# A change to a kernel

A Trainium2 kernel in Tile. Each change is traced through the code before it is run; then its result is given, and at the end why.

## The inputs

From the reference program:

~~~python
D_MODEL = 1024
BATCH = 1
SEQ = 1024
DEPTH = 1
GRID_W = 64
CTX_LEN = 256
ATT_HEADS = 16
ATT_KV_HEADS = 4
ATT_HEAD_DIM = 64
ATT_GROUP = ATT_HEADS // ATT_KV_HEADS
WINDOW = 128
ATT_BLOCK = 128
ROPE_BASE = 10000.0
ATT_SCALE = ATT_HEAD_DIM ** -0.5
ML_HEADS = 4
ML_QK_DIM = 128
ML_V_DIM = 256
ML_CHUNK = 128
D_FF = 2816
CONV_W = 3
EPS = 1e-6
NEG_INF = -1e30
ATT_Q_W = ATT_HEADS * ATT_HEAD_DIM
ATT_KV_W = ATT_KV_HEADS * ATT_HEAD_DIM
ML_QK_W = ML_HEADS * ML_QK_DIM
ML_V_W = ML_HEADS * ML_V_DIM
ML_GATE_W = 2 * 2 * ML_HEADS
IN_SPLITS = (ATT_Q_W, ATT_KV_W, ATT_KV_W, ML_QK_W, ML_QK_W, ML_V_W, ML_V_W, ML_GATE_W, D_MODEL, D_MODEL)
IN_W = ATT_Q_W + 2 * ATT_KV_W + 2 * ML_QK_W + 2 * ML_V_W + ML_GATE_W + 2 * D_MODEL
kernel_name = "hybrid_mlstm_swa_dit_layer"
_drawn_inputs = setup_inputs
def setup_inputs(seed: int = 0) -> dict:
    key = jax.random.key(seed)
    ks = jax.random.split(key, 24)
    f32 = jnp.float32
    def nrm(k, shape, scale):
        return jax.random.normal(k, shape, f32) * scale
    gate_offset = jnp.array([0.0, 3.0], f32).reshape(1, 1, 2, 1)
    return {
        "x": nrm(ks[0], (BATCH, SEQ, D_MODEL), 1.0),
        "c": nrm(ks[1], (BATCH, D_MODEL), 1.0),
        "ctx": nrm(ks[2], (BATCH, CTX_LEN, D_MODEL), 1.0),
        "c_ctx": nrm(ks[3], (D_MODEL,), 1.0),
        "w_mod": nrm(ks[4], (DEPTH, D_MODEL, 6 * D_MODEL), 0.5 * D_MODEL ** -0.5),
        "b_mod": nrm(ks[5], (DEPTH, 6 * D_MODEL), 0.02),
        "norm1_w": 1.0 + nrm(ks[6], (DEPTH, D_MODEL), 0.02),
        "w_in": nrm(ks[7], (DEPTH, D_MODEL, IN_W), D_MODEL ** -0.5),
        "q_norm_w": 1.0 + nrm(ks[8], (DEPTH, ATT_HEAD_DIM), 0.02),
        "k_norm_w": 1.0 + nrm(ks[9], (DEPTH, ATT_HEAD_DIM), 0.02),
        "attn_sink": nrm(ks[10], (DEPTH, ATT_HEADS), 0.5),
        "ml_gate_b": gate_offset + nrm(ks[11], (DEPTH, 2, 2, ML_HEADS), 0.3),
        "ml_norm_w": 1.0 + nrm(ks[12], (DEPTH, ML_V_W), 0.02),
        "w_branch_att": nrm(ks[13], (DEPTH, ATT_Q_W, D_MODEL), ATT_Q_W ** -0.5),
        "w_branch_ml": nrm(ks[14], (DEPTH, ML_V_W, D_MODEL), ML_V_W ** -0.5),
        "w_out": nrm(ks[15], (DEPTH, D_MODEL, D_MODEL), D_MODEL ** -0.5),
        "norm2_w": 1.0 + nrm(ks[16], (DEPTH, D_MODEL), 0.02),
        "w_up": nrm(ks[17], (DEPTH, D_MODEL, 2 * D_FF), D_MODEL ** -0.5),
        "conv_w": nrm(ks[18], (DEPTH, CONV_W, 2 * D_FF), CONV_W ** -0.5),
        "conv_b": nrm(ks[19], (DEPTH, 2 * D_FF), 0.02),
        "w_down": nrm(ks[20], (DEPTH, D_FF, D_MODEL), D_FF ** -0.5),
    }
def setup_inputs(seed=0):
    import zlib
    import numpy as np
    out = dict(_drawn_inputs(seed))
    spreads = {}
    factors = {'ctx': 4.151,
     'b_mod': 2.872,
     'norm1_w': 8.0,
     'q_norm_w': 8.0,
     'k_norm_w': 8.0,
     'attn_sink': 8.0,
     'ml_norm_w': 33.067,
     'norm2_w': 8.0,
     'conv_b': 8.0}
    for name, (base, spread) in spreads.items():
        noise = np.random.default_rng([zlib.crc32(name.encode()), seed]).standard_normal(out[name].shape)
        drawn = base * np.exp(spread * noise) if base else spread * noise
        out[name] = jnp.asarray(drawn.astype(out[name].dtype))
    for name, factor in factors.items():
        out[name] = (out[name] * factor).astype(out[name].dtype)
    return out
~~~

## The kernel

This version passes the check below. Parts that the changes do not touch are left out, as marked.

~~~python
import math
from contextlib import ExitStack
import concourse.bass as bass
import concourse.tile as tile
from concourse import mybir
from concourse._compat import with_exitstack
F32 = mybir.dt.float32
F32R = mybir.dt.float32r
AF = mybir.ActivationFunctionType
ALU = mybir.AluOpType
AX = mybir.AxisListType
PSUM = bass.MemoryType.PSUM
DRAM = bass.MemoryType.DRAM
P = 128
D = 1024
L = 1024
NCTX = 256
NT = NCTX + L
KT = D // P
NB = L // P
NCB = NCTX // P
# ... lines 22 to 30 left out
NFC = DFF // P
# ... lines 32 to 37 left out
def split_from(nc, hi, lo, src, eng="v"):
    copy_act(nc, hi, src)
    (nc.vector if eng == "v" else nc.gpsimd).tensor_tensor(lo, src, hi.bitcast(F32), op=ALU.subtract)
class Weights:
    def __init__(self, nc, tc, ctx, width, bufs, raw_bufs, name):
# ... lines 43 to 48 left out
        self.lp = ctx.enter_context(tc.tile_pool(name=f"{name}_l", bufs=bufs, reuse_waits="tile"))
    def pair(self, src, n, block=None):
        nc = self.nc
        self.n += 1
        i = self.n
        if block is None:
            raw = self.rp.tile([P, 2, self.W], F32, tag="raw", name=f"{self.name}r{i}")[:, :, :n]
        else:
            raw = block(f"{self.name}b{i}")[:, : 2 * n].rearrange("p (k c) -> p k c", k=2)
        nc.sync.dma_start(raw, src)
        h = self.hp.tile([P, 2, self.W], F32R, tag="h", name=f"{self.name}h{i}")[:, :, :n]
        lo = self.lp.tile([P, 2, self.W], F32R, tag="l", name=f"{self.name}l{i}")[:, :, :n]
        split_from(nc, h, lo, raw)
        return h, lo
    def load(self, src, n, block=None):
        out = []
        for k2 in range(KT // 2):
            h, lo = self.pair(src[:, 2 * k2 : 2 * k2 + 2, :], n, block)
            for j in range(2):
                out.append((h[:, j], lo[:, j]))
        return out
def mm3(nc, ps, lhs, rhs, ls, rs, start=True, stop=True):
# ... lines 71 to 80 left out
def layer_kernel(ctx: ExitStack, tc: tile.TileContext, A: dict, out: bass.AP, dbg=None):
    nc = tc.nc
    dbg = dbg or {}
    cp = ctx.enter_context(tc.tile_pool(name="cp", bufs=1, reuse_waits="tile"))
    dr = ctx.enter_context(tc.tile_pool(name="dr", bufs=1, space=DRAM, reuse_waits="tile"))
    ident = cp.tile([P, P], F32, name="ident")
    nc.sync.dma_start(ident, A["ident"])
# ... lines 88 to 95 left out
    mods = cp.tile([P, 4, KT], F32, name="mods")
    m2 = cp.tile([P, 3, KT], F32, name="m2")
    g_d = [dr.tile([1, D], F32, name=f"g{i}_d") for i in range(2)]
    sil = cp.tile([P, KT, 2], F32, name="sil")
    psx = ExitStack()
    ps1 = psx.enter_context(tc.tile_pool(name="ps_mm", bufs=2, space=PSUM, reuse_waits="tile"))
    pst = psx.enter_context(tc.tile_pool(name="ps_tp", bufs=3, space=PSUM, reuse_waits="tile"))
# ... lines 103 to 106 left out
    hH = [hp.tile([P, L], F32R, name=f"hH{k}") for k in range(KT)]
    hL = [hp.tile([P, L], F32R, name=f"hL{k}") for k in range(KT)]
    hT = list(zip(hH, hL))
    gtile = hp.tile([P, NBLK, 16], F32, name="gtile")
    gb = hp.tile([P, 16], F32, name="gb")
    def mm_tile(name):
        return ps1.tile([P, 512], F32, tag="mm", name=name)
    def fl_tile(name):
        return ps1.tile([P, 512], F32, tag="fl", name=name, bufs=1)
    def tp_tile(name):
        return pst.tile([P, 512], F32, tag="tp", name=name)
    def s_tile(name):
        return pss.tile([P, 1024], F32, tag="s", name=name)
    kx_d = dr.tile([NCB, P, MLH * DQK], F32, name="kx_d")
    vx_d = dr.tile([NCB, P, MLH * DV], F32, name="vx_d")
    E = Ctx()
    E.__dict__.update(
        nc=nc, tc=tc, A=A, ident=ident, expo=expo, vecT=vecT, mods=mods, m2=m2, g_d=g_d, wmod={}, hT=hT, gtile=gtile, gb=gb, dr=dr, out=out,
        attT_d=attT_d, mlT_d=mlT_d, sga_d=sga_d, sgm_d=sgm_d, kx_d=kx_d, vx_d=vx_d, sil3=sil, sil=sil[:, :, 0], dbg=dbg,
        mm_tile=mm_tile, fl_tile=fl_tile, tp_tile=tp_tile, s_tile=s_tile, psx_s=psx_s,
    )
    E.wts = Weights(nc, tc, ph1, 400, 5, 2, "w1")
    with ExitStack() as st:
        at = attention_setup(E, st)
        stage_startup(E, at)
        if "hT" in dbg:
            for k in range(KT):
                nc.sync.dma_start(dbg["hT"][0, k * P : (k + 1) * P], hH[k].bitcast(F32))
                nc.sync.dma_start(dbg["hT"][1, k * P : (k + 1) * P], hL[k].bitcast(F32))
        if dbg.get("stop") != "hT":
            stage_attention(E, st, at)
# ... lines 138 to 142 left out
    if dbg.get("stop") in ("hT", "att"):
# ... lines 144 to 157 left out
def dump(nc, tc, src, dst):
    with tc.tile_pool(name="dump", bufs=2, reuse_waits="tile") as dp:
# ... lines 160 to 163 left out
def mod_product(E, pool, n):
    nc, (i, k) = E.nc, divmod(n, KT)
    q, o = i // 2, i % 2 * 4
    if k == 0:
        E.macc = pool.tile([P, 512], F32, tag="macc", name=f"macc{i}", bufs=1)
    ws, bufs = E.wmod, 1 if q < 3 else 3
    for m in range(n, min(n + bufs, 48 if q < 3 else 64)):
        if m not in ws:
            ws[m] = pool.tile([P, 512], F32, tag="wmod", name=f"wmb{m}", bufs=bufs)
            nc.sync.dma_start(ws[m], E.A["w_modB"][m // KT][:, m % KT])
    w = ws.pop(n)
    if k == 0:
        nc.vector.tensor_scalar(E.macc, w, E.sil[:, 0:1], None, op0=ALU.mult)
    else:
        nc.vector.scalar_tensor_tensor(E.macc, w, E.sil[:, k : k + 1], E.macc, op0=ALU.mult, op1=ALU.add)
    if k < KT - 1:
        return
    ps = E.tp_tile(f"ms{i}")
    for j in range(4):
        nc.tensor.matmul(ps[:, j : j + 1], E.macc[:, j * P : (j + 1) * P], E.expo[:, 0:1], start=True, stop=True)
    b0 = 32 + (2 + q) * KT + o
    nc.vector.scalar_tensor_tensor(
        E.m2[:, q % 3, o : o + 4], ps[:, :4], -2.0, E.vecT[:, b0 : b0 + 4], op0=ALU.mult, op1=ALU.add
    )
    if i in (1, 7):
        pg = E.tp_tile(f"gT{q}")
        nc.tensor.transpose(pg[:KT, :P], E.m2[:, 0], E.ident)
        row = pool.tile([P, 512], F32, tag="wmod", name=f"grow{q}", bufs=bufs)[:KT, :P]
        nc.vector.tensor_copy(row, pg[:KT, :P])
        nc.sync.dma_start(E.g_d[q // 3].rearrange("o (k c) -> (o k) c", c=P), row)
def attention_setup(E, st):
    nc, tc, A = E.nc, E.tc, E.A
    ap = st.enter_context(tc.tile_pool(name="at1", bufs=1, reuse_waits="tile"))
    at = Ctx()
    maskA = ap.tile([P, 640], F32, name="maskA")
    mask7 = ap.tile([P, 512], F32, name="mask7")
    nsink = ap.tile([P, 16], F32, name="nsink")
    sink = ap.tile([P, 16], F32, name="sink")
    qw = ap.tile([P, 2, HD], F32, name="qw")
    TA = [ap.tile([P, NB, HD], F32, name=f"TA{i}") for i in range(2)]
    TB = [ap.tile([P, NB, HD], F32, name=f"TB{i}") for i in range(2)]
    def constants():
        nc.sync.dma_start(qw[:, 0], A["q_norm_w"].to_broadcast([P, HD]))
        nc.sync.dma_start(qw[:, 1], A["k_norm_w"].to_broadcast([P, HD]))
    def tables(cs):
        nc.sync.dma_start(cs, A["rope"].rearrange("(b p) c -> p b c", p=P))
        nc.sync.dma_start(sink, A["sink"].to_broadcast([P, 16]))
        nc.sync.dma_start(E.gb, A["gate_b"].to_broadcast([P, 16]))
        nc.sync.dma_start(maskA, A["maskA"])
        nc.sync.dma_start(mask7, A["mask7"])
        nc.gpsimd.tensor_scalar(nsink, sink, -1.0, 1.0, op0=ALU.mult, op1=ALU.mult)
        cosb, sinb = cs[:, :, 0:32], cs[:, :, 32:64]
        for i in range(2):
            w1 = qw[:, i, None, 0:32].to_broadcast([P, NB, 32])
            w2 = qw[:, i, None, 32:64].to_broadcast([P, NB, 32])
            nc.gpsimd.tensor_tensor(TA[i][:, :, 0:32], cosb, w1, op=ALU.mult)
            nc.gpsimd.tensor_tensor(TA[i][:, :, 32:64], cosb, w2, op=ALU.mult)
            nc.vector.scalar_tensor_tensor(TB[i][:, :, 0:32], sinb, -1.0, w2, op0=ALU.mult, op1=ALU.mult)
            nc.gpsimd.tensor_tensor(TB[i][:, :, 32:64], sinb, w1, op=ALU.mult)
    KcA = ap.tile([P, NKV, NCTX], F32R, name="KcA")
    KcB = ap.tile([P, NKV, NCTX], F32R, name="KcB")
    Vc = ap.tile([P, NCB, NKV, P], F32R, name="Vc")
    at.__dict__.update(maskA=maskA, mask7=mask7, nsink=nsink, sink=sink, qw=qw, TA=TA, TB=TB, KcA=KcA, KcB=KcB, Vc=Vc, constants=constants, tables=tables)
    return at
def stage_startup(E, at):
    nc, tc, A, ident, expo, vecT, mods = E.nc, E.tc, E.A, E.ident, E.expo, E.vecT, E.mods
    mm_tile, tp_tile, s_tile, wts = E.mm_tile, E.tp_tile, E.s_tile, E.wts
    H = KT // 2
    with ExitStack() as st:
        sp = st.enter_context(tc.tile_pool(name="st1", bufs=1, reuse_waits="tile"))
        wp = st.enter_context(tc.tile_pool(name="stw", bufs=2, reuse_waits="tile"))
        xp = st.enter_context(tc.tile_pool(name="stx", bufs=11, reuse_waits="tile"))
        def block(name):
            return xp.tile([P, D], F32, tag="x", name=name)
        rows = sp.tile([P, 2, P], F32, name="vrows")
        nc.sync.dma_start(rows, A["vecs"].rearrange("(a p) c -> p a c", p=P))
        pv = tp_tile("pv")
        for a in range(2):
            nc.tensor.transpose(pv[:, a * P : (a + 1) * P], rows[:, a], ident)
        nc.vector.tensor_copy(vecT, pv[:, :256])
        sil = E.sil3
        nc.scalar.activation(
            sil.rearrange("p k c -> p c k"), vecT[:, 0:16].rearrange("p (c k) -> p c k", c=2), AF.Silu
        )
        ss = sp.tile([P, NBLK], F32, name="ss")
        rs = sp.tile([P, NBLK], F32, name="rs")
        def load(i):
            t = block(f"x{i}")
            src = A["ctx"][i * P : (i + 1) * P] if i < NCB else A["x"][(i - NCB) * P : (i - NCB + 1) * P]
            nc.sync.dma_start(t, src)
            return t
        def norm(i, t):
            junk = wp.tile([P, D], F32, tag="junk", name=f"xj{i}", bufs=1)
            nc.scalar.activation(junk, t, AF.Square, accum_out=ss[:, i : i + 1])
# ... lines 258 to 273 stand in the diff
                nc.vector.tensor_tensor(mods[:, 2 + c, ks], pTv[:, 0, c], bT[:, 0, ks], op=ALU.add)
                nc.vector.scalar_tensor_tensor(mods[:, c, ks], pTv[:, 1, c], 1.0, bT[:, 1, ks], op0=ALU.add, op1=ALU.add)
                nc.vector.tensor_tensor(mods[:, c, ks], mods[:, c, ks], vecT[:, 16 + H * i : 16 + H * i + H], op=ALU.mult)
        def modulated(c, k, hi, lo, src, nm):
            w = hi.shape[1]
            f = sp.tile([P, 512], F32, tag="hf", name=f"hf{nm}", bufs=3)[:, :w]
            nc.scalar.activation(f, src, AF.Identity, bias=mods[:, 2 + c, k : k + 1], scale=mods[:, c, k : k + 1])
            split_from(nc, hi, lo, f)
        hc = [[sp.tile([P, NCTX], F32R, name=f"hc{x}{k}") for x in "HL"] for k in range(KT)]
        xc = []
        def turn_context(k2):
            pt = tp_tile(f"xct{k2}")
            for j in range(2):
                for c in range(NCB):
                    k = 2 * k2 + j
                    nc.tensor.transpose(
                        pt[:, (2 * j + c) * P : (2 * j + c + 1) * P], xc[c][:, k * P : (k + 1) * P], ident
                    )
            return pt
        def context(k2, pt):
# ... lines 294 to 321 stand in the diff
            kh = kk[:, : 2 * w].rearrange("p (h r d) -> p h r d", r=2, d=HD)
            kv = kf.rearrange("p (h d) -> p h d", d=HD)
            for r in range(2):
                copy_act(nc, kh[:, :, r].bitcast(F32R), kv)
            kl = wp.tile([P, 512], F32, tag="kl", name=f"kl{name}", bufs=1)
            kl4 = kl[:, : 2 * w].rearrange("p (h r d) -> p h r d", r=2, d=HD)
            for r in range(2):
                nc.vector.tensor_tensor(kl4[:, :, r].bitcast(F32R), kv, kh[:, :, r], op=ALU.subtract)
            return kk, kl
        def both(ps, w, n, ks):
            for k in ks:
                for c in range(NCB):
                    mm3(nc, ps[c][:, :n], hc[k : k + 2], w[k : k + 2], sl(c * P, P), sl(0, n), k == 0, k == KT - 2)
        X = {}
        def latent(t, k):
            pt = tp_tile(f"xt{t}_{k}")
            for c in range(4):
                nc.tensor.transpose(pt[:, c * P : (c + 1) * P], X[4 * t + c][:, k * P : (k + 1) * P], ident)
            hi, lo = E.hT[k]
            ts = sl(t * 512, 512)
            modulated(0, k, hi[:, ts], lo[:, ts], pt, f"{t}_{k}")
        pieces = [(t, k) for t in range(2) for k in range(KT)]
        def latents(n):
            for _ in range(min(n, len(pieces))):
                t, k = pieces.pop(0)
                if k == 0:
# ... lines 348 to 361 stand in the diff
            nc.vector.tensor_tensor(at.Vc[:, c, :, HD:P], pv, at.Vc[:, c, :, 0:HD].bitcast(F32), op=ALU.subtract)
        def context_keys():
            for c in range(NCB):
                ps = pkc[c]
                sq = wp.tile([P, 256], F32, tag="sq", name=f"sqc{c}", bufs=1)
                nc.scalar.activation(sq, ps[:, :256], AF.Square)
                rstd = wp.tile([P, 4], F32, tag="ssc", name=f"ssc{c}", bufs=2)
                nc.vector.tensor_reduce(rstd, sq.rearrange("p (h d) -> p h d", d=HD), axis=AX.X, op=ALU.add)
                nc.gpsimd.tensor_scalar(rstd, rstd, 1.0 / HD, EPS, op0=ALU.mult, op1=ALU.add)
                nc.gpsimd.tensor_tensor(rstd, rstd, expo[:, :4], op=ALU.pow)
                kf = wp.tile([P, 256], F32, tag="qf", name=f"kcf{c}", bufs=2)
                kv4 = kf.rearrange("p (h d) -> p h d", d=HD)
                nc.vector.tensor_tensor(
                    kv4, ps[:, :256].rearrange("p (h d) -> p h d", d=HD), rstd[:, :, None].to_broadcast([P, NKV, HD]), op=ALU.mult
                )
                nc.vector.tensor_tensor(kv4, kv4, at.qw[:, 1, None, :].to_broadcast([P, NKV, HD]), op=ALU.mult)
                kk, kl = k_stack(kf, NKV, f"c{c}")
                for src, dst in ((kk, at.KcA), (kl, at.KcB)):
                    pt = tp_tile(f"kct{c}")
                    for h in range(NKV):
                        nc.tensor.transpose(pt[:, h * P : (h + 1) * P], src[:, h * P : (h + 1) * P], ident)
                    copy_act(nc, dst[:, :, c * P : (c + 1) * P], pt.rearrange("p (h t) -> p h t", h=NKV))
        cs = sp.tile([P, NB, HD], F32, name="cs")
        for i in range(4):
            if i % 2:
                ps2 = s_tile(f"cx{i}")
                pcx = [ps2[:, c * 512 : (c + 1) * 512] for c in range(NCB)]
            else:
                pcx = [mm_tile(f"cx{i}_{c}") for c in range(NCB)]
            w = []
            for k in range(0, KT, 2):
                h, lo = wts.pair(A["w_cx"][i][:, k : k + 2, :], 388, block)
                w += [(h[:, j], lo[:, j]) for j in range(2)]
                both(pcx, w + [None] * (KT - len(w)), 388, (k,))
                latents(1)
                if i == 1 and k < 4:
                    for c in range(2 * k, 2 * k + 4, 2):
                        X[4 + c // 2] = load(NCB + 4 + c // 2)
            if i == 2:
                at.tables(cs)
            if i == 0:
                context_keys()
            for c in range(NCB):
                ps = pcx[c]
                kvx = wp.tile([P, 388], F32, tag="kvx", name=f"kvx{i}_{c}", bufs=3)
                a, z = i * 388, (i + 1) * 388
                mk, mv = min(max(512 - a, 0), 388), min(1536 - a, 388)
                if mk > 0:
                    copy_act(nc, kvx[:, :mk], ps[:, :mk], scale=DQK ** -0.5)
                    nc.sync.dma_start(E.kx_d[c][:, a : a + mk], kvx[:, :mk])
                if mk < mv:
                    nc.vector.tensor_copy(kvx[:, mk:mv], ps[:, mk:mv])
                    nc.sync.dma_start(E.vx_d[c][:, a + mk - 512 : a + mv - 512], kvx[:, mk:mv])
                if mv < 388:
                    nc.vector.tensor_tensor(E.gtile[:, c], ps[:, mv:388], E.gb, op=ALU.add)
def stage_attention(E, st, at):
    nc, tc, A, ident, expo, hT, wts, vecT = E.nc, E.tc, E.A, E.ident, E.expo, E.hT, E.wts, E.vecT
    mm_tile, tp_tile, s_tile, attT_d = E.mm_tile, E.tp_tile, E.s_tile, E.attT_d
    maskA, mask7, nsink, sink, TA, TB = at.maskA, at.mask7, at.nsink, at.sink, at.TA, at.TB
    KcA, KcB, Vc = at.KcA, at.KcB, at.Vc
    kp = st.enter_context(tc.tile_pool(name="atk", bufs=2, reuse_waits="tile"))
    wp = st.enter_context(tc.tile_pool(name="atw", bufs=2, reuse_waits="tile"))
    pp = st.enter_context(tc.tile_pool(name="atp", bufs=4, reuse_waits="tile"))
    fp = st.enter_context(tc.tile_pool(name="atf", bufs=2, reuse_waits="tile"))
    dp = st.enter_context(tc.tile_pool(name="atm", bufs=1, reuse_waits="tile"))
    G = {}
    S1, S2, S3, S4 = {}, {}, {}, {}
    def proj(g, b):
        if b == 0:
            G[g] = dict(
                w=wts.load(A["w_att0"] if g == 0 else A["w_att"][g - 1], 400 if g == 0 else 384),
                KA=kp.tile([P, L], F32R, tag="KA", name=f"KA{g}"),
                KB=kp.tile([P, L], F32R, tag="KB", name=f"KB{g}"),
                V=kp.tile([P, NB, P], F32R, tag="V", name=f"V{g}"),
            )
        n = f"{g}_{b}"
        ps = mm_tile(f"pq{n}")
        wn = 400 if g == 0 else 384
        mm3(nc, ps[:, :wn], hT, G[g]["w"], sl(b * P, P), sl(0, wn))
        if g == 0:
            nc.vector.tensor_tensor(E.gtile[:, NCB + b], ps[:, 384:400], E.gb, op=ALU.add)
# ... lines 443 to 454 left out
        for i, (o, nh) in enumerate(((0, 4), (256, 1))):
# ... lines 456 to 466 left out
    def stacks(g, b):
# ... lines 468 to 471 left out
        pt = tp_tile(f"qt{n}")
        for i in range(2):
            nc.tensor.transpose(pt[:, i * P : (i + 1) * P], qf[:, i * P : (i + 1) * P], ident)
        nc.tensor.transpose(pt[:, 256:384], kf.rearrange("p r d -> p (r d)"), ident)
        QT = wp.tile([P, 512], F32R, tag="QT", name=f"QT{n}", bufs=3)
        Q4 = QT.rearrange("p (i r t) -> p r i t", i=2, r=2)
        pq = pt[:, 0:256].rearrange("p (i t) -> p i t", i=2)
        halves = slice(0, HD), slice(HD, P)
        for r in range(2):
            hi, lo = halves[r], halves[1 - r]
            copy_act(nc, Q4[hi, r], pq[hi])
            nc.vector.tensor_tensor(Q4[lo, r], pq[hi], Q4[hi, r].bitcast(F32), op=ALU.subtract)
        ts = sl(b * P, P)
        copy_act(nc, G[g]["KA"][:, ts], pt[:, 256:384])
        nc.vector.tensor_tensor(G[g]["KB"][:, ts], pt[:, 256:384], G[g]["KA"][:, ts].bitcast(F32), op=ALU.subtract)
        S2[(g, b)] = (QT, ss)
    def scores(g, b):
# ... lines 489 to 492 left out
        W = nl + NCTX
# ... lines 494 to 498 left out
        for h in range(4):
            ps = s_tile(f"s{n}_{h}")
# ... lines 501 to 505 left out
            pm = pp.tile([P, 640], F32, tag="P", name=f"P{n}_{h}", bufs=8)
            hh = 4 * g + h
            nc.vector.tensor_tensor_reduce(
                pm[:, :W], ps[:, off : off + W], mask[:, :W], scale=ss[:, h : h + 1], scalar=nsink[:, hh : hh + 1],
                op0=ALU.add, op1=ALU.min, accum_out=st4[:, h : h + 1],
            )
            nc.scalar.activation(
                pm[:, :W], pm[:, :W], AF.Exp, bias=st4[:, h : h + 1], scale=-1.0, accum_out=st4[:, 4 + h : 5 + h]
            )
            Ps.append(pm)
# ... lines 516 to 522 left out
    def pv(g, b):
        n = f"{g}_{b}"
        Ps, b0, b1 = S3.pop((g, b))
        nk = b1 - b0 + NCB
        po = mm_tile(f"po{n}")
# ... lines 528 to 533 left out
        for kb in range(nk):
            pt = tp_tile(f"pt{n}_{kb}")
            for h in range(4):
                nc.tensor.transpose(pt[:, h * P : (h + 1) * P], Ps[h][:, kb * P : (kb + 1) * P], ident)
            ph = pp.tile([P, 512], F32R, tag="ph", name=f"ph{n}_{kb}", bufs=3)
            plo = pp.tile([P, 512], F32R, tag="pl", name=f"pl{n}_{kb}", bufs=3)
            split_from(nc, ph, plo, pt)
            parts.append((ph, plo))
# ... lines 542 to 553 left out
    def filler(n):
        c, t = n // 2, n % 2
        if t == 0:
            fh = fp.tile([P, KT, P], F32R, tag="fh", name=f"fh{c}")
            fl = fp.tile([P, KT, P], F32R, tag="fl", name=f"fl{c}")
            for i in range(2):
                raw = wts.rp.tile([P, 2, 400], F32, tag="raw", name=f"fr{c}_{i}").rearrange("p a b -> p (a b)")
                raw = raw[:, :512].rearrange("p (k c) -> p k c", c=P)
                nc.sync.dma_start(raw, A["w_g"][c][:, 4 * i : 4 * i + 4, :])
                split_from(nc, fh[:, 4 * i : 4 * i + 4], fl[:, 4 * i : 4 * i + 4], raw)
            FW[c] = [(fh[:, k], fl[:, k]) for k in range(KT)]
        ps = E.fl_tile(f"g{c}_{t}")
        mm3(nc, ps, FW[c], hT, sl(0, P), sl(t * 512, 512))
# ... lines 567 to 585 left out
def stage_mlstm(E, st):
    nc, tc, A, ident, expo, hT, wts, dr = E.nc, E.tc, E.A, E.ident, E.expo, E.hT, E.wts, E.dr
    mm_tile, tp_tile, s_tile, mlT_d, gtile = E.mm_tile, E.tp_tile, E.s_tile, E.mlT_d, E.gtile
# ... lines 589 to 606 left out
    H = {}
    def orders(h):
        f = list(range(NBLK))
        bk = [1, 0] + list(range(NBLK - 1, NCB - 1, -1))
        return [(0, f), (1, bk)] if h % 2 == 0 else [(1, bk), (0, f)]
    def v_tiles(h, j, src):
# ... lines 613 to 616 left out
        split_from(nc, vh[:, 0:DV], vl[:, 0:DV], src)
        return vh, vl
    def proj_kv(h):
        w = wts.load(A["w_ml"][h], 384)
        ks, vs = [None] * NBLK, [None] * NBLK
        for j in orders(h)[0][1]:
            k = kp.tile([P, DQK], F32, tag="k", name=f"k{h}_{j}")
            if j < NCB:
# ... lines 625 to 628 left out
            else:
                ps = mm_tile(f"kv{h}_{j}")
                mm3(nc, ps[:, :384], hT, w, sl((j - NCB) * P, P), sl(0, 384))
# ... lines 632 to 634 left out
        H[h] = dict(k=ks, V=vs)
    def proj_q(h):
        w = wts.load(A["w_mlqo"][h], 384)
        H[h]["wqo"] = w
        qT = []
        for t in range(2):
            ps = mm_tile(f"q{h}_{t}")
            mm3(nc, ps, w, hT, sl(0, DQK), sl(t * 512, 512))
            qh, ql = b512(f"qh{h}_{t}"), b512(f"ql{h}_{t}")
            split_from(nc, qh, ql, ps)
            qT.append((qh, ql))
        H[h]["qT"] = qT
    def trans_k(h):
        kT = []
        for t in range(2):
            pt = tp_tile(f"kT{h}_{t}")
            for c in range(4):
                nc.tensor.transpose(pt[:, c * P : (c + 1) * P], H[h]["k"][NCB + 4 * t + c], ident)
            kh, kl = b512(f"kh{h}_{t}"), b512(f"kl{h}_{t}")
            split_from(nc, kh, kl, pt)
            kT.append((kh, kl))
        H[h]["kT"] = kT
    def proj_o(h):
        w = H[h]["wqo"]
        sgs = [rp.tile([P, 4, DV], F32, tag="sg", name=f"sg{h}_{t}", bufs=2) for t in range(2)]
        for cc in range(NB) if h % 2 else range(NB - 1, -1, -1):
            ps = mm_tile(f"mo{h}_{cc}")
            mm3(nc, ps[:, :DV], hT, w, sl(cc * P, P), sl(DQK, DV))
            fn = AF.Sigmoid if h == MLH - 1 else AF.Copy
            nc.scalar.activation(sgs[cc // 4][:, cc % 4], ps[:, :DV], fn)
        H[h]["sg"] = sgs
    GC = {}
    def gate_math():
        with ExitStack() as s2:
            gp = s2.enter_context(tc.tile_pool(name="gt", bufs=1, reuse_waits="tile"))
# ... lines 670 to 691 left out
            def place(dst, src_of):
# ... lines 693 to 696 left out
                nc.vector.tensor_copy(b3[:, :, 1::-1], src_of(1, 0, NCB))
                nc.vector.tensor_copy(b3[:, :, NBLK - 1 : NCB - 1 : -1], src_of(1, NCB, NBLK))
# ... lines 699 to 701 left out
            def to_rows(src, name):
                pt = tp_tile(f"gT{name}")
                nc.tensor.transpose(pt[:, :P], src, ident)
                o = t128(name)
                nc.vector.tensor_copy(o[0:64], pt[0:64, :P])
                nc.vector.tensor_copy(o[64:128], pt[64:128, P - 1 :: -1] if False else pt[64:128, 0:P][:, ::-1])
# ... lines 708 to 714 left out
            pr = tp_tile("grow")
            nc.tensor.transpose(pr[0:1, 0:P], b[:, P - 1 : P], ident)
            nc.tensor.transpose(pr[0:1, P : 2 * P], ml[:, P - 1 : P], ident)
            row = gp.tile([1, 3 * P], F32, name="grow_s")
            nc.vector.tensor_copy(row[:, 0 : 2 * P], pr[0:1, 0 : 2 * P])
            mrow = gp.tile([1, P], F32, name="gmrow")
            nc.vector.memset(mrow, 0.0)
            sc = gp.tile([1, 16], F32, name="gsc")
            for d in range(2):
                for h in range(4):
# ... lines 725 to 729 left out
                    nc.vector.tensor_copy(mrow[:, o + 1 : o + NBLK], sc[:, 0 : NBLK - 1])
            pc = tp_tile("gcol")
            nc.tensor.matmul(pc[:, 0:1], mrow, ones[0:1, 0:1], start=True, stop=True)
# ... lines 733 to 745 left out
            nc.vector.tensor_scalar(dg, ident, wI[:, P - 1 : P], None, op0=ALU.mult)
            pd = tp_tile("gdec")
# ... lines 748 to 759 left out
            pcs = tp_tile("gcols")
            for i, (nm, src) in enumerate((("g", g), ("wI", wI), ("wK", wK), ("em", em))):
                nc.tensor.transpose(pcs[:, i * P : (i + 1) * P], nat(src, f"gn{nm}"), ident)
                cols[nm] = i * P
            call = mp.tile([P, 512], F32, name="gcall")
            nc.vector.tensor_copy(call, pcs)
            GC.update(u_d=u_d, dec=dec, col=lambda nm, r: call[:, cols[nm] + r : cols[nm] + r + 1])
    def rowidx(d, h, c):
        if d == 0:
            j = c
        else:
            j = (NCB - 1 - c) if c < NCB else NCB + (NBLK - 1 - c)
        return d * 64 + h * NBLK + j
    def core(h):
        hd = H[h]
# ... lines 775 to 778 left out
        for t in range(2):
            pS = mm_tile(f"S{h}_{t}")
            for c in range(4):
                mm3(nc, pS[:, c * P : (c + 1) * P], [kT[t]], [qT[t]], sl(c * P, P), sl(c * P, P))
            for d in range(2):
                u = wp.tile([P, 4, P], F32, tag="ub", name=f"ub{h}_{t}_{d}", bufs=2)
                tt = t if d == 0 else 1 - t
                r0 = d * 64 + h * NBLK + NCB + 4 * tt
# ... lines 787 to 792 left out
                for c in range(4):
                    r = rowidx(d, h, NCB + 4 * t + c)
# ... lines 795 to 798 left out
                split_from(nc, sh, slo, Dm)
# ... lines 800 to 803 left out
        def update(d, i, c):
            r = rowidx(d, h, c)
            nm = f"{h}_{d}_{i}"
            kh = wp.tile([P, DQK], F32R, tag="kwh", name=f"kwh{nm}", bufs=3)
            kl = wp.tile([P, DQK], F32R, tag="kwl", name=f"kwl{nm}", bufs=3)
# ... lines 809 to 811 left out
            pd = psd.tile([P, 512], F32, tag="d", name=f"dC{nm}")
            mm3(nc, pd[:, :DVA], [(kh, kl)], [VA[c]], sl(0, P), sl(0, DVA))
            if i == 0:
                Cs[d] = wp.tile([P, DVA], F32, tag=f"C{d}", name=f"C{nm}", bufs=1)
# ... lines 816 to 820 left out
            if i >= NCB - 1:
                ch = wp.tile([P, DVA], F32R, tag=f"CH{d}", name=f"CH{nm}", bufs=3)
                cl = wp.tile([P, DVA], F32R, tag=f"CL{d}", name=f"CL{nm}", bufs=3)
                split_from(nc, ch, cl, Cs[d])
                CHL[d][i + 1] = (ch, cl)
        def output(d, i, c, first):
            r = rowidx(d, h, c)
            nm = f"{h}_{d}_{i}"
            cc = c - NCB
            t, o = cc // 4, (cc % 4) * P
            ps = tp_tile(f"o{nm}")
            mm3(nc, ps[:, :DVA], [SD[d][t]], [VA[c]], sl(o, P), sl(0, DVA))
            pi = tp_tile(f"i{nm}")
            mm3(nc, pi[:, :DVA], [qT[t]], [CHL[d].pop(i)], sl(o, P), sl(0, DVA))
            num = wp.tile([P, 260], F32, tag="num", name=f"nm{nm}", bufs=3)
# ... lines 836 to 848 left out
        for i in range(NBLK):
# ... lines 850 to 852 left out
            if i >= NCB:
# ... lines 854 to 859 left out
    def readout(h):
        hf, sgs = H[h]["hf"], H[h]["sg"]
# ... lines 862 to 873 left out
    def turn(h):
        hf = H[h]["hf"]
        for t in halves(h):
            for v in range(2):
                pt = tp_tile(f"mt{h}_{t}_{v}")
                for c in range(4):
                    nc.tensor.transpose(pt[:, c * P : (c + 1) * P], hf[:, 4 * t + c, v * P : (v + 1) * P], ident)
                o = rp.tile([P, 512], F32, tag="mo", name=f"mo{h}_{t}_{v}", bufs=2)
                nc.scalar.activation(o, pt, AF.Copy, scale=mlw[:, 2 * h + v : 2 * h + v + 1])
# ... lines 883 to 900 left out
def stage_tail(E, st):
    nc, tc, A, ident, expo, vecT, dr, out, dbg = E.nc, E.tc, E.A, E.ident, E.expo, E.vecT, E.dr, E.out, E.dbg
    attT_d, mlT_d, sga_d, sgm_d = E.attT_d, E.mlT_d, E.sga_d, E.sgm_d
    mm_tile, tp_tile, s_tile = E.mm_tile, E.tp_tile, E.s_tile
# ... lines 905 to 910 left out
    xts.append(left("xt6", 8))
# ... lines 912 to 916 left out
    def load_w(src, nm, gate=None):
        out = []
        for k4 in range(2):
            raw = rawp.tile([P, 4, 512], F32, tag="raw", name=f"{nm}r{k4}")
            for k2 in range(2):
                E.lastw = nc.sync.dma_start(raw[:, 2 * k2 : 2 * k2 + 2], src[:, 4 * k4 + 2 * k2 : 4 * k4 + 2 * k2 + 2, :])
            for k2 in range(2):
                if gate is not None:
                    two = raw[:, 2 * k2 : 2 * k2 + 2]
                    nc.vector.tensor_tensor(two, two, gate[:, None, :].to_broadcast([P, 2, 512]), op=ALU.mult)
                h, lo = op4(f"{nm}h{k4}_{k2}"), op4(f"{nm}l{k4}_{k2}")
                split_from(nc, h, lo, raw[:, 2 * k2 : 2 * k2 + 2].rearrange("p k c -> p (k c)"))
                for j in range(2):
                    out.append((h[:, j * 512 : (j + 1) * 512], lo[:, j * 512 : (j + 1) * 512]))
# ... lines 931 to 934 left out
    gp = sM.enter_context(tc.tile_pool(name="tlg", bufs=1, reuse_waits="tile"))
# ... lines 936 to 941 left out
    def load_T(src, nm, pools, ts=(0, 1), r=None):
        r = r or [[], []]
        for t in ts:
            for k in range(KT):
                if nm == "aT" and t == 0 and k >= 4:
                    if k % 2 == 0:
                        two = op4(f"{nm}r{k}_{t}", F32)
                    raw = two[:, k % 2 * 512 : k % 2 * 512 + 512]
                else:
                    raw = op2(f"{nm}r{k}_{t}", F32)
                E.last = nc.sync.dma_start(raw, src[k * P : (k + 1) * P, t * 512 : (t + 1) * 512])
                hl = [x512(f"{nm}{x}{k}_{t}", pool=pools[t][k // 4]) for x in "hl"]
                split_from(nc, hl[0], hl[1], raw)
                r[t].append(hl)
# ... lines 956 to 959 left out
    tiles = [(n, t, c) for n in range(2) for t in range(2) for c in range(4)]
# ... lines 961 to 964 left out
    def ahead(pool, src, tag, nm, bufs):
        got, todo = {}, list(range(16))
        def take(i):
            while todo and todo[0] <= i + 3:
                j = todo.pop(0)
                got[j] = pool.tile([P, 512], F32, tag=tag, name=f"{nm}{j}", bufs=bufs)
# ... lines 971 to 980 left out
    def ml_load(q):
        if q in range(16):
            raws[q] = op2(f"mTr{q}", F32)
            nc.sync.dma_start(raws[q], mlT_d[q % KT * P : (q % KT + 1) * P, q // KT * 512 : (q // KT + 1) * 512])
    def ml_split(q):
        if q in raws:
            hl = [x512(f"mT{x}{q}", pool=3 + q // 4) for x in "hl"]
            split_from(nc, *hl, raws[q])
            mT[q // KT].append(hl)
    for i, (n, t, c) in enumerate(tiles):
# ... lines 991 to 994 left out
        ps = mm_tile(f"ya{i}")
# ... lines 996 to 1003 left out
        if i == 11:
            with tc.issue_after(sto.ins):
                wm = load_w(A["w_bm"][0], "wbm0")
    def norm_factors():
        nc.vector.scalar_tensor_tensor(m2[:, 1], m2[:, 1], 1.0, vecT[:, V_N2 : V_N2 + KT], op0=ALU.add, op1=ALU.mult)
        nc.vector.tensor_scalar(m2[:, 1], m2[:, 1], float(D) ** 0.5, None, op0=ALU.mult)
    w = wm
# ... lines 1011 to 1014 left out
    yT = [[None] * KT, [None] * KT]
    gate, first = ahead(gp, sgm_d, "sg", "sgm", 6), ahead(mp, y1_d, "y1", "y1", 4)
    for i, (n, t, c) in enumerate(tiles):
# ... lines 1018 to 1020 left out
        ps = mm_tile(f"ym{i}")
# ... lines 1022 to 1026 left out
        split_from(nc, yh, yl, sg)
# ... lines 1028 to 1037 left out
    def project(n, b, w):
        ps = mm_tile(f"op{n}_{b}")
        mm3(nc, ps, yT[b // 4], w, sl((b % 4) * P, P), sl(0, 512))
        half = acc[b][:, n * 512 : (n + 1) * 512]
        nc.vector.tensor_tensor(half, ps, half, op=ALU.add)
# ... lines 1043 to 1053 left out
    H = KT // 2
    B = {}
    homes = dict(b11=5, b21=6, t2=4, t1=0, b22=1, t3=2, t4=3)
    def put(m, k, src, s=slice(0, 512)):
        if B.setdefault(m, [None] * H)[k] is None:
            B[m][k] = [x512(f"{m}{x}{k}", pool=homes[m]) for x in "hl"]
        split_from(nc, *[o[:, s] for o in B[m][k]], src)
    def affine(f, pt, k):
        nc.scalar.activation(f, pt, AF.Identity, bias=m2[:, 0, k : k + 1], scale=m2[:, 1, k : k + 1])
    def raw0(k):
        return acc[k // 2][:, (k % 2) * 512 : (k % 2 + 1) * 512]
    def first_half(k0):
        for k in range(k0, k0 + H):
            pt = tp_tile(f"x2t{k}")
            for c in range(4):
                nc.tensor.transpose(pt[:, c * P : (c + 1) * P], xs[c][k // 4][:, (k % 4) * P : (k % 4 + 1) * P], ident)
            affine(raw0(k), pt, k)
            put("b11" if k < H else "b21", k % H, raw0(k))
    RAW, t2r = [[], []], g1b.rearrange("p (k t) -> p k t", k=H)
    cols = slice(0, 256), slice(256, 512)
    sub = lambda o, a, b: nc.vector.tensor_tensor(o, a, b, op=ALU.subtract)
    def pair_sums(g, k, f):
        pt = tp_tile(f"x2p{g}_{k}")
        for i in range(2):
            for c in range(2):
                o = (2 * i + c) * P
                nc.tensor.transpose(pt[:, o : o + P], acc[4 + 2 * g + c][:, (k + i * H) * P : (k + i * H + 1) * P], ident)
        for i in range(2):
            affine(f[:, cols[i]], pt[:, cols[i]], k + i * H)
        RAW[g].append(f)
# ... lines 1084 to 1087 left out
        b21 = raw0(k + H)[:, cols[g]]
# ... lines 1089 to 1092 left out
    def put_t1(g):
        for k in range(H):
            put("t1", k, raw0(k)[:, cols[g]], cols[g])
    psc = E.psx_s
    U = Units(
        nc, lambda j: A["w_up"][j], lambda n: rawp.tile([P, KT, 256], F32, tag="raw", name=n), op4, op2,
        lambda tag, n: dict(A=mm_tile, B=tp_tile, C=lambda n: E.c_tile(n))[tag](n),
# ... lines 1100 to 1109 left out
    E.c_tile = lambda n: psc.tile([P, 512], F32, tag="C", name=n)
# ... lines 1111 to 1125 left out
    first_half(H)
    project(1, 6, w)
    square(6)
    fa = [op2(f"fa{k}", F32) for k in range(H)]
    for k in range(H):
# ... lines 1131 to 1135 left out
    for k in range(H):
# ... lines 1137 to 1141 left out
    for k in range(H):
# ... lines 1143 to 1147 left out
    for k in range(H):
# ... lines 1149 to 1153 left out
    for k in range(H):
        for g in range(2):
            put("b22", k, RAW[g][k][:, cols[1]], cols[g])
    for k in range(H):
        put("t4", k, raw0(k + H))
    E.__dict__.update(xm_d=xm_d, g2b=g2b, sA=sA, sX=sX, x512=x512, rawp=rawp, op4=op4, op2=op2, accp=accp, U=U)
    stage_ffn(E, st)
def product(nc, ps, lhs, rhs, start, stop=True):
# ... lines 1162 to 1164 left out
        nc.tensor.matmul(ps, lh, rh, start=start and i == 0, stop=False, skip_group_check=True)
        nc.tensor.matmul(ps, lh, rl, start=False, stop=False, skip_group_check=True)
        nc.tensor.matmul(ps, ll, rh, start=False, stop=stop and i == n - 1, skip_group_check=True)
class Units:
    def __init__(self, nc, src, raw, op4, op2, bank, out, B):
        self.nc, self.src, self.raw, self.op4, self.op2, self.bank, self.out, self.B = nc, src, raw, op4, op2, bank, out, B
# ... lines 1171 to 1175 left out
    def op(pair, o):
        return [(pair[0][:, o + k], pair[1][:, o + k]) for k in range(4)]
    def pair(self, j, nm, new, src):
        p = self.v(new(f"{nm}h{j}")), self.v(new(f"{nm}l{j}"))
        split_from(self.nc, *p, src)
        return p
    def lead(self, j):
        self.raws[j] = raw = self.raw(f"ur{j}")
        self.nc.sync.dma_start(raw, self.src(j))
        self.R1[j] = self.pair(j, "r1", self.op4, raw[:, :, 0:P])
# ... lines 1186 to 1201 left out
    def prep(self, j):
        raw, t = self.raws[j], self.nc.vector.tensor_tensor
# ... lines 1204 to 1208 left out
        self.Q[j] = [self.pair(j, "q1", self.op4, s12)]
    def prep2(self, j):
        raw, t = self.raws.pop(j), self.nc.vector.tensor_tensor
# ... lines 1212 to 1215 left out
        self.Q[j] += [self.pair(j, "q2", self.op4, s34), self.pair(j, "r2", self.op2, a22)]
# ... lines 1217 to 1238 left out
def stage_ffn(E, st):
    nc, tc, A, vecT, dr, out = E.nc, E.tc, E.A, E.vecT, E.dr, E.out
# ... lines 1241 to 1243 left out
    NK, H = NFC // 2, slice(0, 512)
# ... lines 1245 to 1248 left out
    def conv_gate(j, ua, ug):
        res = []
        for u, ch in ((ua, j), (ug, NFC + j)):
# ... lines 1252 to 1257 left out
            res.append(r)
# ... lines 1259 to 1265 left out
    def weight_sums(k):
# ... lines 1267 to 1273 left out
        for i, o in enumerate((wa[:, t0], wb[:, t1], wa[:, t1], wb[:, t0])):
# ... lines 1275 to 1301 left out
    def operands(i):
        p, k0, n = pieces[i]
        if i % 7 < 2:
            raw = rawp.tile([P, 2, D], F32, tag="raw", name=f"dr{i}")
# ... lines 1306 to 1308 left out
        raw = [r.rearrange("p (k c) -> p k c", k=2) for r in raw]
        out = []
        for r, src in zip(raw, PRODS[p]):
            nc.sync.dma_start(r[:, :n], src(k0, n))
        for k in range(n):
            pairs = []
            for r, x in zip(raw, "fw"):
                pr = [E.x512(f"d{x}{y}{i}_{k}", pool=homes[i % len(homes)]) for y in "hl"]
                split_from(nc, *pr, r[:, k])
                pairs.append(pr)
            out.append(pairs)
# ... lines 1320 to 1343 left out
    def finish(q, ps, add):
# ... lines 1345 to 1347 left out
        for c in range(4):
            x = dx.tile([P, 512], F32, tag="xm", name=f"xm{q}{c}")
            nc.sync.dma_start(x, xm_d[(4 * r + c) * P : (4 * r + c + 1) * P, ns])
            xm.append(x)
# ... lines 1352 to 1360 left out
    def ahead(q, add):
        r, ns = q[0], (t0, t1)[q[1]]
        xm = []
        for c in range(4):
# ... lines 1365 to 1368 left out
            xm.append(x)
        return xm
    TAIL = 3
    xb = lambda p: [f(f"dx{p}_{c}") for c, f in enumerate((E.fl_tile, E.c_tile, E.c_tile, E.tp_tile))]
    yb = lambda p: [f(f"dy{p}_{c}") for c, f in enumerate((E.tp_tile, E.tp_tile, E.mm_tile, E.mm_tile))]
# ... lines 1374 to 1376 left out
        ps = banks[p] = banks[p - 2] if p in (2, 5, 6) else (yb if p % 2 else xb)(p)
# ... lines 1378 to 1414 left out
def host_arrays(inp):
# ... lines 1416 to 1422 left out
    a["ident"] = np.eye(P, dtype=np.float32)
# ... lines 1424 to 1429 left out
    wm = f["w_mod"][0]
    a["w_modA"] = np.stack([pk(np.concatenate([wm[:, i * 512 : i * 512 + 512], wm[:, 1024 + i * 512 : 1536 + i * 512]], axis=1)) for i in range(2)])
    a["w_modB"] = np.stack([pk(wm[:, 2048 + q * 512 : 2560 + q * 512]) for q in range(8)])
# ... lines 1433 to 1436 left out
    a["w_kc"], a["w_vc"] = pk(ak), pk(av)
# ... lines 1438 to 1473 left out
def kernel(**inputs):
# ... lines 1475 to 1479 left out
    A = {
# ... lines 1481 to 1488 left out
~~~

## The check

Each version is built for the chip and then run in the instruction-level simulator with its race detector on. The run must end, and the outputs must be finite and agree with the reference within bounds. A version can fail by a data race, a semaphore race, a deadlock, NaN or inf, wrong values, a read of memory that it has not written, or a refusal by the build. The simulator fills memory that was never written with NaN and refuses most reads of bytes that still belong to an earlier tile. Tile gives a tile its slot at its first write; tiles of one tag take their slots in the order in which the code first writes them, while other ready work may be reordered; a deadlock over slots is found when the kernel is built.

## Change 1, to the kernel above

~~~diff
--- before.py
+++ after.py
@@ -258,16 +258,20 @@
             nc.gpsimd.tensor_scalar(ss[:, i : i + 1], ss[:, i : i + 1], 1.0 / D, EPS, op0=ALU.mult, op1=ALU.add)
             nc.gpsimd.tensor_tensor(rs[:, i : i + 1], ss[:, i : i + 1], expo[:, 0:1], op=ALU.pow)
             nc.vector.tensor_scalar(t, t, rs[:, i : i + 1], None, op0=ALU.mult)
+        silp = sp.tile([P, KT, 4], F32R, name="silp")
+        split_from(nc, silp[:, :, 0:2], silp[:, :, 2:4], sil)
+        fold = sp.tile([4, 2], F32, name="fold")
+        nc.vector.tensor_tensor(fold, ident[:4, 0:2], ident[:4, 2:4], op=ALU.add)
         pm0 = s_tile("pm0")
-        pm = [[pm0[:2, 0:512], pm0[:2, 512:1024]], [mm_tile("pm2")[:2], mm_tile("pm3")[:2]]]
+        pm = [[pm0[:4, 0:512], pm0[:4, 512:1024]], [mm_tile("pm2")[:4], mm_tile("pm3")[:4]]]
         bT = vecT[:, 32:48].rearrange("p (s k) -> p s k", s=2)
         def modulation(i):
-            mrow = sp.tile([P, 1024], F32, name=f"mrow{i}", tag="mrow")[:2]
+            mrow = sp.tile([P, 1024], F32, name=f"mrow{i}", tag="mrow")[:4]
             nc.vector.tensor_copy(mrow[:, 0:512], pm[i][0])
             copy_act(nc, mrow[:, 512:1024], pm[i][1])
             pT = tp_tile(f"pmT{i}")
             for j in range(8):
-                nc.tensor.transpose(pT[:, 2 * j : 2 * j + 2], mrow[:, j * P : (j + 1) * P], ident[:2, :2])
+                nc.tensor.matmul(pT[:, 2 * j : 2 * j + 2], mrow[:, j * P : (j + 1) * P], fold, start=True, stop=True)
             pTv = pT[:, :16].rearrange("p (s k c) -> p s c k", s=2, c=2)
             ks = slice(H * i, H * i + H)
             for c in (1, 0):
@@ -294,28 +298,6 @@
             for j in range(2):
                 k = 2 * k2 + j
                 modulated(1, k, *hc[k], pt[:, j * NCTX : (j + 1) * NCTX], f"c{k}")
-        for i in range(2):
-            for k in range(KT):
-                w = block(f"wm{i}_{k}")
-                nc.sync.dma_start(w, A["w_modA"][i][:, k])
-                for n in range(2):
-                    nc.tensor.matmul(
-                        pm[i][n], sil[:, k], w[:, n * 512 : (n + 1) * 512], start=k == 0, stop=k == KT - 1
-                    )
-                if i == 0 and k in (3, 4):
-                    xc.append(load(k - 3))
-            if i == 0:
-                modulation(0)
-                for c in range(NCB):
-                    norm(c, xc[c])
-                for k2 in range(2):
-                    context(k2, turn_context(k2))
-        at.constants()
-        wkc = wts.load(A["w_kc"], 256, block)
-        pts = [turn_context(k2) for k2 in (2, 3)]
-        modulation(1)
-        for k2 in (2, 3):
-            context(k2, pts[k2 - 2])
         def k_stack(kf, nh, name):
             w = nh * HD
             kk = wp.tile([P, 512], F32, tag="kk", name=f"kk{name}", bufs=1)
@@ -348,14 +330,48 @@
                     for c in range(4):
                         norm(NCB + 4 * t + c, X[4 * t + c])
                 latent(t, k)
+        def weights(i, k):
+            w = block(f"wm{i}_{k}")
+            nc.sync.dma_start(w, A["w_modA"][i][:, k])
+            s = k if i == 0 else H + k % H
+            hi, lo = E.hT[s]
+            split_from(nc, hi, lo, w)
+            for n in range(2):
+                for j, part in enumerate((hi, lo)):
+                    nc.tensor.matmul(
+                        pm[i][n], silp[:, k], part[:, n * 512 : (n + 1) * 512],
+                        start=k + j == 0, stop=k + j == KT,
+                    )
+        def part(src, k, nm):
+            h, lo = wts.pair(src[:, k : k + 2, :], 256, block)
+            return [None] * k + [(h[:, j], lo[:, j]) for j in range(2)]
+        for k in range(KT):
+            weights(0, k)
+            if k in (3, 4):
+                xc.append(load(k - 3))
+        modulation(0)
+        for c in range(NCB):
+            norm(c, xc[c])
+        for k2 in range(2):
+            context(k2, turn_context(k2))
+        ps2 = s_tile("pkc")
+        pkc = [ps2[:, c * 512 : (c + 1) * 512] for c in range(NCB)]
+        pvc = [E.fl_tile("pvc0"), tp_tile("pvc1")]
+        for ps, src, nm in ((pkc, A["w_kc"], "k"), (pvc, A["w_vc"], "v")):
+            for k in range(0, H, 2):
+                both(ps, part(src, k, nm), 256, (k,))
+        for k in range(KT):
+            weights(1, k)
+        at.constants()
+        pts = [turn_context(k2) for k2 in (2, 3)]
+        modulation(1)
+        for k2 in (2, 3):
+            context(k2, pts[k2 - 2])
         for c in range(4):
             X[c] = load(NCB + c)
-        pkc = [mm_tile(f"pkc{c}") for c in range(NCB)]
-        both(pkc, wkc, 256, range(0, KT, 2))
-        wvc = wts.load(A["w_vc"], 256, block)
-        ps2 = s_tile("pvc")
-        pvc = [ps2[:, c * 512 : (c + 1) * 512] for c in range(NCB)]
-        both(pvc, wvc, 256, range(0, KT, 2))
+        for ps, src, nm in ((pkc, A["w_kc"], "k"), (pvc, A["w_vc"], "v")):
+            for k in range(H, KT, 2):
+                both(ps, part(src, k, nm), 256, (k,))
         for c in range(NCB):
             pv = pvc[c][:, :256].rearrange("p (h d) -> p h d", d=HD)
             copy_act(nc, at.Vc[:, c, :, 0:HD], pv)
~~~

### Trace

**Step 1. The hunks in order.**
- Hunk 1 adds `silp` [128, 8, 4] F32R and `fold` [4, 2] to pool `st1`, and widens `pm` and `mrow` from 2 to 4 rows. It also turns the eight transposes into `pmT{i}` into matmuls against `fold`. Banks: `pm0` (tag s), `pm2`/`pm3` (tag mm), `pmT` (tag tp).
- Hunk 2 removes the old modulation loop, the whole-matrix load `wkc`, the `pts` pair, `modulation(1)` and the last two `context` calls from this place.
- Hunk 3 adds `weights`, which splits each `w_modA` block into `E.hT[s]`, and `part`, which loads one weight pair. The order becomes: modulation 0, context 0 and 1, the first half of the key and value products, weights 1, `pts`, modulation 1, context 2 and 3, then the second half. `pkc` moves from mm to s, and `pvc` moves from s to `[E.fl_tile("pvc0"), tp_tile("pvc1")]`.

**Step 2. Is the split stationary operand right?** `split_from(nc, silp[:, :, 0:2], silp[:, :, 2:4], sil)` puts the rounded value in columns 0:2 and the remainder in 2:4. `sil` here is `E.sil3`, shape [128, 8, 2], so the shapes match. `silp[:, k]` is [128, 4] and gives 4 output rows; with moving `hi` and then `lo` the four partial products are all formed. `fold` is `ident[:4, 0:2] + ident[:4, 2:4]`: rows (1,0), (0,1), (1,0), (0,1). Hence `mrow.T @ fold` adds rows 0 and 2, and rows 1 and 3, giving [128, 2] for each j. The arithmetic holds.

**Step 3. Start and stop flags.** `start=k + j == 0` is true only at k=0, j=0. `stop=k + j == KT` is true at k=7, j=1 and nowhere else, since 7+1=8. For k=3 both flags are false, so the middle trips accumulate. `pm[i][0]` and `pm[i][1]` are separate 512-column banks, so one start does not clear the other's bits. Each `pmT` matmul is a whole group on its own two columns; the Trainium skill on PSUM says that a first matmul clears written bits and not data, so the other columns keep their values.

**Step 4. Scratch in `E.hT`.** `hi` and `lo` are [128, 1024], as is the block `w`. For i=0, s runs 0 to 7. For i=1, `H + k % H` gives 4,5,6,7,4,5,6,7, so k=4 overwrites the slot of k=0 after its matmuls; access tracking on the tile orders that. `latent` writes the real values later, through the same tiles. The name `part` inside `weights` is a local loop variable and does not hide the function `part` elsewhere.

**Step 5. Weight pools.** `part` makes one pair and `both` uses it at once with `ks=(k,)`, reading `w[k]` and `w[k+1]` after `[None] * k`. With k=4 the list has 6 entries and the slice 4:6 is the real pair. Tags h and l have 5 slots, so this needs less room than four pairs held together. The SBUF growth is 128 bytes plus 8 per partition before padding, which is small.

**Step 6. PSUM slots by tag.** `ps_mm` gives mm 2 and fl 1, `ps_tp` gives tp 3: six banks of eight. An s tile takes 4 KiB, two banks, so one s slot is all that fits. `pkc` follows `pm0` in s: `pm0` is read for the last time in `modulation(0)`, which needs nothing from `pkc`, so that slot frees. mm holds `pm2` and `pm3` from `weights(1, 0)` until `modulation(1)`; `pkc` no longer asks for mm. `pvc0` has fl to itself. These three tags close on their own lines.

**Step 7. Does tag tp still have room?** The new code first writes tp tiles in this order: `pv`, `pmT0`, `xct0`, `xct1`, `pvc1`, `xct2`, `xct3`, `pmT1`.
- `pv`, `pmT0`, `xct0` and `xct1` are read by copies and activations that depend only on modulation 0, so they free.
- `pvc1` is first written by `both(ps, part(src, k, nm), 256, (k,))` at k=0 for "v". It is accumulated at k=2, then at k=4 and 6 in the last loop, and read by `copy_act(nc, at.Vc[:, c, :, 0:HD], pv)` for c=1 and the subtract after it. It stays live until then. One slot is held.
- `pts = [turn_context(k2) for k2 in (2, 3)]` writes `xct2` and `xct3`. The second and third slots are held.
- `modulation(1)` then runs `pT = tp_tile("pmT1")` and needs a fourth slot.

**Step 8. Can one of the three free before `pmT1`?** `xct2` is released after `context(2, pts[0])`, which calls `modulated(1, k, ...)` for k=4 and 5. That activation takes `bias=mods[:, 2 + c, k : k + 1]`, here `mods[:, 3, 4:5]`. With `ks = slice(H * i, H * i + H)`, columns 4 to 7 are written only by `modulation(1)`, out of `pTv`, a view of `pmT1`. So `xct2` waits for `pmT1`. `xct3` waits likewise, for k=6 and 7. `pvc1` needs its products at k=4 and 6, whose `hc[4]` to `hc[7]` come from those same contexts. All three holders therefore wait for the tile that wants their slot.

**Step 9. Could reordering escape this?** Ready work may move, but first writes within one tag keep the code's order, so `pmT1` cannot precede `xct2` or `xct3`. Nor can `pvc1` be delayed past them. In the earlier version only `xct2`, `xct3` and `pmT1` were live there, exactly three, because `pvc` sat in s; that spare room is what the new `tp_tile("pvc1")` consumes. The cycle is closed on every schedule.

**Step 10. Remaining places.** `at.constants()` still precedes `context_keys`, which reads `at.qw`. `xc` is loaded at k=3 and 4, before `norm(c, xc[c])`. In the final loop `s_tile("cx1")` follows `context_keys`, which ends the reads of `pkc`. The bodies of `mm3` and `copy_act` are left out and do not bear on the slot count.

**Step 11. Weighing.** The values, flags and shapes trace through cleanly. The tp tag is asked for four tiles at once with three slots, and each holder depends on the fourth. This is certain on every schedule and comes before any simulated value, so the forecast is a deadlock over slots found at the build.

Verdict before the run: it deadlocks (chance of passing: 3 in 100).

### Result

The version deadlocked.

~~~text
DeadlockException: Deadlock detected!
Tile pmT1_448 (needed by I-449, InstMatmult from kernel.py::274) is waiting for a slot of tag 'tp' of pool 'ps_tp' (bufs=3); all of that tag's slots are held by pvc1_296, xct2_435, xct3_440.
Tile w1h12_669 (needed by I-671, InstActivation from kernel.py::37) is waiting for a slot of tag 'h' of pool 'w1_h' (bufs=5); all of that tag's slots are held by w1h11_642, w1h5_489, w1h6_507, w1h7_525, w1h8_543.
Tile w1b15_817 (needed by I-818, InstDMACopy from kernel.py::58) is waiting for a slot of tag 'x' of pool 'stx' (bufs=11); all of that tag's slots are held by w1b12_667, w1b13_755, w1b14_786, x2_479, x3_481, x4_483, x5_485, x6_782, x7_784, x8_813, x9_815.
Tile w1r27_1178 (needed by I-1179, InstDMACopy from kernel.py::58) is waiting for a slot of tag 'raw' of pool 'w1_raw' (bufs=2); all of that tag's slots are held by w1r25_1166, w1r26_1172.
Tile wmb9_2183 (needed by I-2184, InstDMACopy from kernel.py::173) is waiting for a slot of tag 'wmod' of pool 'atm' (bufs=1); all of that tag's slots are held by wmb8_1984.
Tile macc1_1983 (needed by I-1986, InstTensorScalarPtr from kernel.py::176) is waiting for a slot of tag 'macc' of pool 'atm' (bufs=1); all of that tag's slots are held by macc0_1275.
If the tiles on a line above must be live at the same time, raise bufs= for their tag or give some of them another tag.
  line 1501, in kernel: with tile.TileContext(nc) as tc:
~~~

## Trying a fix

Step 8 found this cycle. In the first line of the message, `pmT1_448` wants a `tp` slot while `pvc1_296`, `xct2_435` and `xct3_440` hold all 3. Writing `pmT1` before both context turns leaves only `pvc1` held, keeps the new accumulators, and lets `mods` be computed.

~~~diff
--- before.py
+++ after.py
@@ -364,6 +364,6 @@
             weights(1, k)
         at.constants()
+        modulation(1)
         pts = [turn_context(k2) for k2 in (2, 3)]
-        modulation(1)
         for k2 in (2, 3):
             context(k2, pts[k2 - 2])
~~~

With `pvc1` held, `pmT1` and `xct2` fill the other two slots. `pmT1` frees once `mods` is written, so `xct3` can follow, and both contexts then drain into `hc`. The second halves can finish and release `pvc1` before any latent tile asks for `tp`. The later lines of the message look like work stalled behind this cycle. The remaining risk is a value fault that the deadlock hid, since `silp` and `fold` are new. Chance of passing: 87 in 100.

The patched version passed the check.

The patched version passed, although it was not run on a chip. That confirms the slot cycle, and it showed no value fault behind it. The patch cures the fault: both accumulators and the split modulation product stay. It gives up an overlap that the code had before, since neither `xct2` nor `xct3` can now be written ahead of `pmT1`.

## Why change 1 failed

The rule that decides the case comes from the check's description: first writes in one tag follow code order, so a tile that the holders wait for cannot be written ahead of them. The same `pts` line passed before the change because `pvc` was in `s` and first written after the contexts; `xct2`, `xct3` and `pmT1` then filled three slots exactly.

On a chip. The build stops while the instructions are being ordered, so no program exists and nothing reaches a chip.

The trace in hindsight. The forecast was right, and steps 7 and 8 decided it.

Step 7 is false where it says that the readers of `pv` and the others "depend only on modulation 0": the copy of `pv` into `vecT` comes before it and feeds it through `bT`. The readers of `pmT0` are also not those of a context tile: the `pmT0` columns are read by `tensor_tensor` and `scalar_tensor_tensor` calls inside `modulation(0)`. The slots still free, so the finding stands.

Step 9 is false in "that spare room": three live tiles in three slots left none. `pvc1` took a slot that was needed.

Step 6's single `s` slot rests on a left-out pool line, inferred from the bank count. The first result left the values, flags and `hT` reuse of steps 2 to 4 unsettled; the patched version keeps those lines and passed.

To carry over. When a tile is moved into a shared tag, list the tag's first writes in code order over the time that the tile stays live and check that the holders never fill every slot while a later tile of the tag must be written before any of them can be released.
